# A change to a kernel

A Trainium2 kernel in raw Bass. Each change is traced through the code before it is run; then its result is given, and at the end why.

## The inputs

From the reference program:

~~~python
D_MODEL = 1024
BATCH = 1
SEQ = 512
DEPTH = 2
HEAD_DIM = 64
FOURIER_WIDTH = D_MODEL // 4
FOURIER_CH = HEAD_DIM
N_FOURIER_GROUPS = FOURIER_WIDTH // FOURIER_CH
ATTN_WIDTH = D_MODEL // 2
N_Q_HEADS = ATTN_WIDTH // HEAD_DIM
N_KV_HEADS = 2
KV_WIDTH = N_KV_HEADS * HEAD_DIM
MEM_WIDTH = D_MODEL // 4
N_MEM_HEADS = MEM_WIDTH // HEAD_DIM
N_MEM = 256
MIX_WIDTH = FOURIER_WIDTH + ATTN_WIDTH + MEM_WIDTH
IN_WIDTH = FOURIER_WIDTH + ATTN_WIDTH + 2 * KV_WIDTH + MEM_WIDTH
WINDOW = 128
BLOCK = 128
ROPE_THETA = 10000.0
D_FF = -(-8 * D_MODEL // (3 * 256)) * 256
EPS = 1e-6
NEG_INF = -1e30
D_FF_2 = 2816
NORM_EPS = 1e-6
LRU_WIDTH = 512
LRU_HEADS = 8
LRU_HEAD_DIM = LRU_WIDTH // LRU_HEADS
LRU_CONV_WIDTH = 4
LRU_C = 8.0
MLA_HEADS = 8
QK_NOPE_DIM = 64
QK_ROPE_DIM = 32
V_HEAD_DIM = 64
Q_LORA_RANK = 384
KV_LORA_RANK = 256
Q_BLOCK = 128
CONV_CH = 512
CONV_WIDTH = 31
N_BRANCH = 3
IN_A = 2 * LRU_WIDTH
IN_B = Q_LORA_RANK + KV_LORA_RANK + QK_ROPE_DIM
def setup_inputs(seed=0):
    out = dict(first_inputs(seed))
    for name, value in second_inputs(seed + 1).items():
        if name != "x":
            out[name + "_2"] = value
    return out
def setup_inputs(seed=0):
    import zlib
    import numpy as np
    out = dict(_drawn_inputs(seed))
    spreads = {}
    factors = {'sink': 8.0,
     'ffn1_norm_2': 8.0,
     'mix_norm_2': 4.463,
     'lru_conv_b_2': 2.886,
     'lru_b_gate_2': 25.369,
     'q_norm_2': 8.0,
     'kv_norm_2': 8.0,
     'conv_dw_b_2': 20.977,
     'conv_ln_g_2': 64.0,
     'conv_ln_b_2': 64.0,
     'conv_b_out_2': 47.665,
     'ffn2_norm_2': 8.0,
     'final_norm_2': 21.48,
     'b_in_2': 2.826}
    for name, (base, spread) in spreads.items():
        noise = np.random.default_rng([zlib.crc32(name.encode()), seed]).standard_normal(out[name].shape)
        drawn = base * np.exp(spread * noise) if base else spread * noise
        out[name] = __import__('jax').numpy.asarray(drawn.astype(out[name].dtype))
    for name, factor in factors.items():
        out[name] = (out[name] * factor).astype(out[name].dtype)
    return out
~~~

## The kernel

This version passes the check below. Parts that the changes do not touch are left out, as marked.

~~~python
from contextlib import ExitStack
import numpy as np
import concourse.bass as bass
from concourse import mybir
F32 = mybir.dt.float32
F32R = mybir.dt.float32r
I32 = mybir.dt.int32
ALU = mybir.AluOpType
ACT = mybir.ActivationFunctionType
P = 128
DEPTH = 2
SEQ = 512
D = 1024
DC = D // P
# ... lines 15 to 19 left out
WINDOW_HEADS = 8
# ... lines 21 to 23 left out
LC = LRU // P
# ... lines 25 to 27 left out
QK = 96
# ... lines 29 to 36 left out
MASKED = -1e30
# ... lines 38 to 48 left out
    at, columns = 0, {}
# ... lines 50 to 54 left out
    at = -(-at // P) * P
# ... lines 56 to 74 left out
CONSTS = {}
def constants():
# ... lines 77 to 80 left out
        CONSTS[name] = (sum(p.shape[1] for p in parts), a.shape[1])
# ... lines 82 to 84 left out
    causal = np.where(i[None, :] <= i[:, None], 0.0, MASKED)
# ... lines 86 to 90 left out
    before = np.where(i[None, :] >= i[:, None], 0.0, MASKED)
# ... lines 92 to 119 left out
    def one(self, name, by=1):
        self.n[name] = self.n.get(name, 0) + by
        return by
# ... lines 123 to 127 left out
    def next(self, name, by=1):
        self.one(name, by)
        return self.now(name)
# ... lines 131 to 170 left out
def two_blocks(nc, t, out):
    columns, n_param_tiles = param_columns()
# ... lines 173 to 181 left out
    xT = place("xT", [P, DC, SEQ])
# ... lines 183 to 187 left out
    ident = place("ident", [P, P])
    ones = place("ones", [P, P])
    rot96 = place("rot96", [P, QK])
    causal = place("causal", [P, SEQ])
    freq = place("freq", [P, 2])
    params = place("params", [P, n_param_tiles * P])
    stats = place("stats", [P, 4, 32])
    sinks = place("sinks", [P, DEPTH * WINDOW_HEADS])
    minus_sinks = place("minus_sinks", [P, DEPTH * WINDOW_HEADS])
# ... lines 197 to 215 left out
    rows = place("rows", [P, n_param_tiles, P], at=REGION_A)
    out_tok = place("out_tok", [P, TC, D], at=REGION_A)
    REGION_B = top[0]
    h_hi = place("h_hi", [P, FC, SEQ], F32R)
    h_lo = place("h_lo", [P, FC, SEQ], F32R)
    x_tok = place("x_tok", [P, TC, D], at=REGION_B)
# ... lines 222 to 239 left out
    A11, A12, A21, A22 = ((slice(0, 4), 0), (slice(4, 8), 0), (slice(0, 4), 1), (slice(4, 8), 1))
# ... lines 241 to 249 left out
        at = {"S1": 2 * slot, "S4": 2 * slot + 1, "A22": 4}[name]
# ... lines 251 to 255 left out
        at = ("S1", "S4").index(name)
# ... lines 257 to 275 left out
        at = b1[0]
        b1[0] += 4 * int(np.prod(shape[1:]))
        assert b1[0] <= top[0]
        return place(name, shape, dt, at=at)
# ... lines 280 to 293 left out
    c1 = {name: in_b("c_" + name, [P, CONSTS[name][1]])
# ... lines 295 to 324 left out
    def window_quads(q, k, v):
        quads = []
        for kv in range(2):
            for b in range(TC):
# ... lines 329 to 335 left out
                quads.append(dict(rows=rows, n=(end - first) * P, vs=vs, sink=4 * kv,
# ... lines 337 to 339 left out
    def memory_quads(q, k, v):
        quads = []
        for pair in range(MEM_HEADS // 2):
            for c in range(2):
# ... lines 344 to 348 left out
                quads.append(dict(rows=rows, n=MEM, vs=vs, sink=None, mask=causal[:, 0:MEM],
                                  out=y_mix[:, 6 + pair, 2 * c * P:2 * (c + 1) * P].rearrange("p (t e) -> p t e", t=2)))
        return quads
    def mla_row(r):
        return slice(r * (r + 1) // 2 * P, (r + 1) * (r + 2) // 2 * P)
    stack = ExitStack()
    with stack:
        G = [stack.enter_context(nc.psum_tensor(f"products{i}", [P, 2, SEQ], F32)) for i in range(2)]
        B4, B5, B6, B7 = (stack.enter_context(nc.psum_tensor(f"small{i}", [P, SEQ], F32)) for i in range(4))
        sems = {}
        def sem(name):
            sems[name] = stack.enter_context(nc.semaphore(name))
            return sems[name]
        raw_loaded = [sem("raw_loaded0"), sem("raw_loaded1")]
        hi_ready = sem("hi_ready")
        lo_ready = sem("lo_ready")
# ... lines 365 to 370 stand in the diff
        sin_done = sem("sin_done")
        x_ready = sem("x_ready")
        src_ready = sem("src_ready")
        ah_ready, al_ready = sem("ah_ready"), sem("al_ready")
# ... lines 375 to 399 left out
        conv_done, mean_ready, centred, ln_ready = (sem(n) for n in ("conv_done", "mean_ready", "centred", "ln_ready"))
        gate_ready, merged_ready = sem("gate_ready"), sem("merged_ready")
        gain_loaded, tok_copied, x_added = sem("gain_loaded"), sem("tok_copied"), sem("x_added")
# ... lines 403 to 409 stand in the diff
            return params[0:last, l * step + first + c:l * step + first + c + 1]
        row_order = (3, 2, 1, 0)
        score_banks = [B4[:], B5[:], B6[:], B7[:]]
# ... lines 413 to 432 left out
        def token_banks(p):
            return ([G[p][:, 0, :], G[p][:, 1, :], G[1 - p][:, 0, :], G[1 - p][:, 1, :]], [B4[:], B5[:], B6[:], B7[:]])
# ... lines 435 to 441 left out
        def w_bank(pair):
            return (B4, B5)[pair][:, 0:HALF]
# ... lines 444 to 452 left out
            return rs_b[:, v % 2 * HALF:(v % 2 + 1) * HALF]
        def wide(ap, n):
            return ap.unsqueeze(1).broadcast_to([ap.shape[0], n, ap.shape[-1]])
# ... lines 456 to 462 stand in the diff
            def unit(*parts):
                s = c.unit % 2
                c.unit += 1
                assert len(parts) == 2
                sp.wait_ge(lo_ready, c.next("lo_ready"))
                c.apart(sp)
                for w, l, row, nk, first, n, at in parts:
                    sp.dma_start(
# ... lines 471 to 481 left out
            def ffn(w1, w2, l, label):
                tall(w1, l, 0)
                tall(w1, l, FF)
                for i in c.turns(sp, 1, FF // (2 * P), PER_TURN["ffn_in"], "ffn_in"):
# ... lines 486 to 490 left out
                for i in c.turns(sp, 0, 2, PER_TURN["ffn_out"], "ffn_out"):
# ... lines 492 to 504 left out
            for l in range(DEPTH):
# ... lines 506 to 525 left out
                for i in c.turns(sp, 0, 2, PER_TURN["w_out"], "w_out"):
# ... lines 527 to 529 left out
            for t_ in range(TC):
                for half in range(2):
                    sp.wait_ge(final_ready, 2 * t_ + half + 1)
                    tokens, channels = slice(t_ * P, (t_ + 1) * P), slice(half * SEQ, (half + 1) * SEQ)
                    sp.dma_start(out[0, tokens, channels], out_tok[:, t_, channels]).then_inc(stored, 16)
            sp.wait_ge(stored, 2 * TC * 16)
        @block.tensor
        def _(pe):
# ... lines 538 to 575 left out
            def by_tokens(hi, lo, halves, before, last_stage=False):
# ... lines 577 to 604 left out
                def turn(i, t):
                    return pe.transpose(banks[i][:, t * P:(t + 1) * P], y_tok[:, t, i * P:(i + 1) * P], ident[:])
# ... lines 607 to 632 left out
            def spread_groups(totals, banks):
                for bank, total in zip(banks, totals):
                    pe.wait_ge(diag_ready, c.next("diag_ready"))
                    pe.matmul(bank, ones[:], total, start=True, stop=True).then_inc(sum_ready, 1)
# ... lines 637 to 639 left out
            def seven():
# ... lines 641 to 643 left out
                for v, name in SEVEN_ORDER:
# ... lines 645 to 679 left out
                    for k in range(4):
                        cut, part = slice(k * P, (k + 1) * P), slice(k * HALF, (k + 1) * HALF)
# ... lines 682 to 693 left out
            def x_by_tokens(first):
                for m in range(first, first + 4):
# ... lines 696 to 698 left out
                    for j in range(4):
                        mm = pe.transpose((B4, B5, B6, B7)[m % 4][:, j * P:(j + 1) * P],
                                          xT[:, 4 * half + j, t * P:(t + 1) * P], ident[:])
                    mm.then_inc(turned, 1)
# ... lines 703 to 725 left out
            def latent_attention():
                for i in range(MLA_HEADS + 2):
# ... lines 728 to 734 left out
                    if i >= 2:
                        h = i - 2
                        out = mla_out[h // 2 % 2][h % 2 * HEAD:(h % 2 + 1) * HEAD, :]
                        def turn(kb):
                            for r in range(kb, TC):
                                at = mla_row(r).start + kb * P
                                mm = pe.transpose(turn_bank(kb)[:, (r - kb) * P:(r - kb + 1) * P],
                                                  mla_prob[h % 3][:, at:at + P], ident[:])
# ... lines 743 to 757 left out
                                turn(kb + 2)
                c.one("m_ready")
                c.one("o_used", 2)
# ... lines 761 to 769 stand in the diff
                    mm = pe.transpose((B4, B5)[i % 2][:, tc * P:(tc + 1) * P], x_tok[:, tc, i * P:(i + 1) * P], ident[:])
                mm.then_inc(turned, 1)
            pe.wait_ge(rows_loaded, c.next("rows_loaded", 16 * len(row_loads)))
# ... lines 773 to 778 stand in the diff
                    if i == 0:
                        pe.wait_ge(mem_loaded, c.next("mem_loaded", 16))
                    else:
                        pe.wait_ge(swap_copied, c.next("swap_copied"))
                    for j in range(4):
                        mm = pe.transpose(B6[:, j * P:(j + 1) * P],
                                          mem_tok[:, j % 2, (2 * i + j // 2) * P:(2 * i + j // 2 + 1) * P], ident[:])
# ... lines 786 to 793 left out
                def keys(j):
                    for bank, name in ((B4, f"dup{j}"), (B5, f"rot_k{j}")):
                        if j:
                            pe.wait_ge(rot_used, c.next("rot_used"))
                        pe.matmul(bank[:], c1[name][:], zkv[:, 0, :], start=True, stop=True).then_inc(rot_ready, 1)
                first_pair = c.group % 2
                def first_keys():
# ... lines 801 to 804 left out
                    for j in range(TC):
                        mm = pe.transpose(B6[:, j * P:(j + 1) * P], zkv[:, 1, j * P:(j + 1) * P], ident[:])
# ... lines 807 to 821 left out
                for i in range(2):
                    pe.wait_ge(rot_used, c.next("rot_used"))
                    pe.matmul((B4, B5)[i][:], c1["rot_q"][:], qT[:, i, :], start=True, stop=True).then_inc(rot_ready, 1)
# ... lines 825 to 864 left out
                def fill(i, part):
# ... lines 866 to 871 left out
                    elif i == 6 and part == 0:
                        pe.wait_ge(fill_read, c.next("fill_read"))
                        for j in range(4):
                            mm = pe.transpose(fill_bank[:, j * P:(j + 1) * P],
                                              vmT[:, j % 2, (j // 2) * P:(j // 2 + 1) * P], ident[:])
# ... lines 877 to 891 left out
                for i in range(len(quads) + 1):
# ... lines 893 to 905 left out
                    if i:
                        qd = quads[i - 1]
                        blocks = qd["n"] // P
                        def turn(j):
                            tiles = prob[:, (i - 1) % 2, :, :]
                            for r in range(4):
                                mm = pe.transpose(turn_bank(n_turned + j)[:, r * P:(r + 1) * P], tiles[:, r, j * P:(j + 1) * P], ident[:])
# ... lines 913 to 939 left out
                spread_groups(totals[:2], (B4[:], B5[:]))
# ... lines 941 to 949 left out
            for l in range(DEPTH):
# ... lines 951 to 964 left out
                for i in range(LC):
# ... lines 966 to 968 left out
                    for j in range(2):
                        pe.matmul((B4, B5, B6, B7)[i % 2 * 2 + j][:], gate_w[:, i, j, :], xa[:, i, :],
# ... lines 971 to 981 left out
                spread_groups(totals, (B4[:], B5[:]))
# ... lines 983 to 987 left out
                pe.matmul(B5[0:QK, :], rot96[0:QK, :], craw[0:QK, 5, :], start=True, stop=True).then_inc(rot_ready, 1)
                all_read_out()
                for h in range(MLA_HEADS):
                    if h >= 2:
                        pe.wait_ge(swap_copied, c.next("swap_copied"))
                    for j in range(TC):
                        mm = pe.transpose((B6, B7)[h % 2][:, j * P:(j + 1) * P], kv_head[:, h, j * P:(j + 1) * P], ident[:])
# ... lines 995 to 997 left out
                def rotated(heads):
                    for h in heads:
                        if h >= 1:
                            pe.wait_ge(rot_used, c.next("rot_used"))
                        pe.matmul((B4, B5)[h % 2][0:QK, :], rot96[0:QK, :], q_head[0:QK, h, :], start=True, stop=True).then_inc(rot_ready, 1)
# ... lines 1003 to 1023 left out
                for j in range(DC // 2):
                    for b in range(2):
                        take_unit()
                        piece([eight(0), eight(UNIT // 2)])
                        if (j, b) == (DC // 2 - 1, 0):
                            pe.wait_ge(conv_done, c.next("conv_done"))
                            for i in range(LC):
                                mm = pe.matmul(B4[:], ones[:], conv[:, i, :], start=i == 0, stop=i == LC - 1)
                            mm.then_inc(mean_ready, 1)
                    take_unit()
                    for b in range(2):
                        piece([four(b * P, 2 * P, ya_hi, ya_lo), four(UNIT // 2 + b * P, 2 * P, yb_hi, yb_lo)])
                        if (j, b) == (DC // 2 - 1, 0):
                            sum_groups([conv_squares[0]], columns=B5[:])
# ... lines 1038 to 1061 left out
        def _(act):
            c = Tally("scalar")
            c.n.update(read_out0=1, read_out1=1, sq_used=1)
            def split_hi():
                s = c.split % 2
                c.split += 1
                act.wait_ge(raw_loaded[s], c.next(f"raw_loaded{s}", 32))
                act.activation(w_hi[:, s, :], raw[:, s, :], ACT.Copy).then_inc(hi_ready, 1)
            def unit_done(pieces=1):
                act.wait_ge(piece_done, c.next("piece_done", pieces))
                split_hi()
# ... lines 1073 to 1080 left out
                c.one(f"read_out{out_name()}")
            def square(src, n=SEQ, at_register=False):
                act.wait_ge(sq_used, c.now("sq_used"))
                if at_register:
# ... lines 1085 to 1098 stand in the diff
                for i in range(DC):
                    if i >= 3:
                        act.wait_ge(sq_used, c.now("sq_used") - 2)
                    act.activation(X[:, (0, 2, 3)[i % 3], :], xT[:, i, :], ACT.Square).then_inc(sq_ready, 1)
                    c.one("sq_used")
            def high_and_square(chunks, gain):
                group_read()
                c.apart(act)
                for i in chunks if gain else ():
                    c.apart(act)
                    act.activation(a_hi[:, i, :], xT[:, i, :], ACT.Copy, scale=col(*gain, i)).then_inc(ah_ready, 1)
                for i in chunks:
                    if i >= 3:
                        act.wait_ge(sq_used, c.now("sq_used") - 2)
                    act.activation(X[:, (0, 2, 3)[i % 3], :], xT[:, i, :], ACT.Square).then_inc(sq_ready, 1)
                    c.one("sq_used")
            def seven():
# ... lines 1116 to 1118 left out
                def half_high(name):
                    act.activation(X_FORMS[name][0], x_sum(name), ACT.Copy).then_inc(half_hi, 1)
                def high_aa(v):
# ... lines 1122 to 1127 left out
                    act.activation(quads_of(w_forms("AA", v, s)[0]), whole, ACT.Copy).then_inc(form_hi, 1)
                def high_sums(name, v, n):
                    act.wait_ge(sums_ready, at["sums_ready"] + 2 * v + n)
                    s = (c.split - 1) % 2
                    act.activation(w_forms(name, v, s)[0], w_pair_sum(name, v, s), ACT.Copy).then_inc(form_hi, 1)
                def high_a22(v):
# ... lines 1134 to 1136 left out
                    act.activation(quads_of(w_form("A22", v, s)[0]), quarter(s, A22), ACT.Copy).then_inc(form_hi, 1)
                def copied(v, name, dst, src):
                    act.wait_ge(seven_done, at["seven_done"] + SEVEN_AT[v, name])
                    act.activation(dst, src, ACT.Copy).then_inc(part_copied, 1)
                def high_of_h(p):
                    act.wait_ge(h_ready, at["h_ready"] + p + 1)
                    act.wait_ge(seven_done, at["seven_done"] + SEVEN_AT[N_SEVEN - 1, LAST_USE[p]])
                    act.activation(h_hi[:, 2 * p:2 * p + 2, :], h_full[:, 2 * p:2 * p + 2, :], ACT.Copy).then_inc(hh_ready, 1)
# ... lines 1145 to 1166 left out
                for v in range(N_SEVEN + 2):
# ... lines 1168 to 1176 left out
                    elif last:
                        act.wait_ge(seven_done, at["seven_done"] + SEVEN_AT[v - 1, "P2"])
                        split_hi()
# ... lines 1180 to 1204 left out
                    if v == N_SEVEN:
                        high_of_h(3)
                        act.wait_ge(seven_done, at["seven_done"] + SEVEN_AT[N_SEVEN - 1, "P2"])
                        split_hi()
# ... lines 1209 to 1212 left out
            def ffn(gain, l, post_norm, between=None, early=False, next_gain=None, squares=True, last=False):
                if not early:
                    operand(gain, l, squares)
# ... lines 1216 to 1234 left out
            def by_tokens(halves):
                for half, (banks, units) in enumerate(zip(token_banks(c.group % 2), halves)):
                    for _ in units[1:]:
                        unit_done()
                    if not half:
                        act.wait_ge(tok_done, c.now("tok_done") + TC)
                        split_hi()
# ... lines 1242 to 1247 left out
            def last_tokens():
                act.dma_start(final_gain[:], t["final_norm_2"].partition_broadcast(P)).then_inc(gain_loaded, 16)
                for half, units in enumerate(FF_UNITS):
                    for u in range(len(units) - 1):
                        act.wait_ge(piece_done, c.next("piece_done"))
                        if not half or u < len(units) - 2:
                            split_hi()
                        for m in {1: range(4), 3: range(4, 2 * TC)}.get(u, ()) if not half else ():
                            act.wait_ge(turned, n_param_tiles + DC + 1 + m)
                            act.activation(out_tok[:, m // 2, m % 2 * SEQ:(m % 2 + 1) * SEQ], (B4, B5, B6, B7)[m % 4][:],
                                           ACT.Copy).then_inc(tok_copied, 1)
                    if not half:
                        act.wait_ge(tok_done, c.now("tok_done") + TC)
                        split_hi()
# ... lines 1262 to 1268 left out
            def latent_attention(leave):
                for i in range(MLA_HEADS + 3):
# ... lines 1271 to 1277 left out
                    for kb in range(TC):
                        if 2 <= i < MLA_HEADS + 2:
                            act.wait_ge(t_ready, c.next("t_ready"))
                            n = (TC - kb) * P
                            act.activation(mla_turned[kb % 2][:, 0:n], turn_bank(kb)[:, 0:n], ACT.Copy).then_inc(pt_ready, 1)
                        if kb == 1 and rows:
                            act.wait_ge(m_ready, c.next("m_ready"))
                        if kb and rows:
                            exponential(rows.pop(0))
                    if rows:
                        exponential(rows.pop(0))
# ... lines 1289 to 1312 stand in the diff
                    act.wait_ge(swap_ready, c.next("swap_ready"))
                    act.activation(memT[:, 2 * i:2 * i + 2, :], B6[:], ACT.Copy).then_inc(swap_copied, 1)
                act.wait_ge(swap_copied, c.next("swap_copied", DC // 2))
                c.apart(act)
                for i in range(DC):
                    act.activation(m_hi[:, i, :], memT[:, i, :], ACT.Copy, scale=col("g_mem", l, i)).then_inc(ah_ready, 1)
# ... lines 1319 to 1322 left out
                act.activation(v_tok[:], B6[:], ACT.Copy).then_inc(swap_copied, 1)
                act.wait_ge(four_ready, c.next("four_ready"))
                act.activation(mf[:], B6[:], ACT.Copy).then_inc(four_copied, 1)
# ... lines 1326 to 1328 left out
                def fourier_copy():
                    act.wait_ge(four_ready, c.next("four_ready"))
                    dst = ab[:, c.fouriers, :] if c.fouriers < TC else y_mix[:, c.fouriers - TC, :]
                    act.activation(dst, fill_bank, ACT.Copy).then_inc(four_copied, 1)
                    c.fouriers += 1
                def turn_copy(n):
                    act.wait_ge(t_ready, c.next("t_ready"))
                    act.activation(turned_quad(n), turn_bank(n), ACT.Copy).then_inc(pt_ready, 1)
                c.fouriers, n_turned = 0, 0
                for i in range(len(quads) + 1):
# ... lines 1339 to 1341 left out
                    if i == 6:
                        act.wait_ge(swap_ready, c.next("swap_ready"))
                        act.activation(vm_tok[:], fill_bank, ACT.Copy).then_inc(swap_copied, 1)
                    if i in (7, 8):
                        fourier_copy()
                    if i < len(quads):
                        qd = quads[i]
                        act.wait_ge(m_ready, c.next("m_ready"))
                        if qd["sink"] is not None:
# ... lines 1351 to 1371 left out
                    if i in (2, 4, 5, 6):
                        act.wait_ge(fill_done, c.next("fill_done", 2))
                        split_hi()
# ... lines 1375 to 1378 left out
                for n, i in enumerate(mix_order):
                    act.wait_ge(src_ready, c.next("src_ready"))
                    act.activation(a_hi[:, i, :], X[:, 2 + n % 2, :], ACT.Copy).then_inc(ah_ready, 1)
# ... lines 1382 to 1384 left out
            def positions():
                act.wait_ge(h_ready, c.now("h_ready"))
                c.apart(act)
                act.dma_start(X[:, 0, :].bitcast(I32), t["positions_2"][0].partition_broadcast(P)).then_inc(
                    pos_loaded, c.one("pos_loaded", 16))
# ... lines 1390 to 1392 left out
            for l in range(DEPTH):
# ... lines 1394 to 1399 left out
                for j in range(4):
# ... lines 1401 to 1403 left out
                    for b in range(2):
                        i = 2 * j + b
                        dst = lru_in[:, i, :] if j < 2 else gelu[:, i - LC, :]
                        act.activation(dst, X[:, 2 + b, :], ACT.Identity if j < 2 else ACT.Gelu_apprx_tanh,
                                       bias=col("b_a", l, i)).then_inc(bias_done, 1)
                for i in range(LC):
                    for j, name in enumerate(("b_r", "b_i")):
                        act.wait_ge(gates_ready, c.next("gates_ready"))
                        c.apart(act)
                        act.activation(sig[:, i, j, :], (B4, B5, B6, B7)[i % 2 * 2 + j][:], ACT.Sigmoid,
# ... lines 1414 to 1452 left out
                for n, i in enumerate(sum(RANKS, ())):
                    act.wait_ge(src_ready, c.next("src_ready"))
                    act.activation(a_hi[:, i, :], X[:, 1 + n % 2, :], ACT.Copy).then_inc(ah_ready, 1)
# ... lines 1456 to 1459 left out
                def take_heads(m, tile, first, end, before=None):
                    for h in range(first, end, 2):
# ... lines 1462 to 1465 left out
                        act.activation(tile[0:m, h:h + 2, :], G[p][0:m], ACT.Copy).then_inc(read_out[p], c.one(f"read_out{p}"))
                    split_hi()
                def high_of_lru(i):
                    act.wait_ge(v_ready, c.next("v_ready"))
                    act.activation(ya_hi[:, i, :], gelu[:, i, :], ACT.Copy).then_inc(ah_ready, 1)
                take_heads(P, kv_head, 0, MLA_HEADS, high_of_lru)
                for h in range(MLA_HEADS):
                    act.wait_ge(swap_ready, c.next("swap_ready"))
                    act.activation(v_head[:, :, h * HEAD:(h + 1) * HEAD],
                                   (B6, B7)[h % 2][:].rearrange("p (t e) -> p t e", t=TC)[:, :, HEAD:P], ACT.Copy).then_inc(swap_copied, 1)
# ... lines 1476 to 1479 left out
                def leave():
                    i = next(pair)
                    act.activation(yb_hi[:, i, :], mla_out[i % 2], ACT.Copy).then_inc(ah_ready, 1)
# ... lines 1483 to 1504 left out
                def merged(j, half):
# ... lines 1506 to 1508 left out
                    act.activation(mg_hi[:, 2 * j:2 * j + 2, :], X[:, 2 * half:2 * half + 2, :], ACT.Copy).then_inc(ah_ready, 1)
                for j in range(0, DC // 2, 2):
                    for half in range(2):
                        unit_done()
                        gate(2 * half, (2 * (j + half) + 2 * DC, 2 * (j + half) + 1 + 2 * DC))
                        if j == 0 and half == 0:
                            for i in range(LC):
# ... lines 1516 to 1520 left out
                                act.activation(yc_hi[:, i, :], conv[:, i, :], ACT.Copy).then_inc(ah_ready, 1)
# ... lines 1522 to 1532 left out
        def _(dve):
# ... lines 1534 to 1536 left out
            def stepped(ins):
                ins.then_inc(dve_step, c.one("dve_step"))
            def split_lo():
                s = c.split % 2
                c.split += 1
                c.one(f"raw_loaded{s}", 32)
                dve.wait_ge(hi_ready, c.next("hi_ready"))
                dve.tensor_tensor(w_lo[:, s, :], raw[:, s, :], w_hi[:, s, :].bitcast(F32), ALU.subtract).then_inc(lo_ready, 1)
# ... lines 1545 to 1554 left out
            def begin_sum():
                stepped(dve.memset(X[:, 1, :], 0.0))
                settled()
# ... lines 1558 to 1586 left out
            def operand():
                for i in range(DC):
                    dve.wait_ge(sq_used, c.now("sq_used"))
                    add_square(tile=(0, 2, 3)[i % 3])
            def low_of(dst, full, hi, signal):
                dve.wait_ge(ah_ready, c.next("ah_ready"))
                dve.tensor_tensor(dst, full, hi.bitcast(F32), ALU.subtract).then_inc(sems[signal], 1)
# ... lines 1594 to 1676 left out
            def last_tokens(scale):
                first, second = token_banks(c.group % 2)
                def add(i, half):
                    dst = out_tok[:, i, half * SEQ:(half + 1) * SEQ]
                    dve.scalar_tensor_tensor(dst, (first, second)[half][i], scale, dst, ALU.mult, ALU.add).then_inc(
# ... lines 1682 to 1686 left out
                def apply(i):
                    dve.wait_ge(pow_done, c.next("pow_done"))
                    for half in range(2):
                        channels = slice(half * SEQ, (half + 1) * SEQ)
                        dve.scalar_tensor_tensor(out_tok[:, i, channels], out_tok[:, i, channels], mean_sq[:, i:i + 1],
                                                 final_gain[:, channels], ALU.mult, ALU.mult).then_inc(final_ready, 1)
# ... lines 1693 to 1716 left out
            def seven(gain, l):
# ... lines 1718 to 1791 left out
                def low_of_h(p):
                    dve.wait_ge(hh_ready, c.next("hh_ready"))
                    two = slice(2 * p, 2 * p + 2)
                    dve.tensor_tensor(h_lo[:, two, :], h_full[:, two, :], h_hi[:, two, :].bitcast(F32),
                                      ALU.subtract).then_inc(hl_ready, c.one("hl_ready"))
                for i in range(N_PLAIN):
# ... lines 1798 to 1819 left out
                    if i == 0:
                        split_lo()
# ... lines 1822 to 1834 left out
                for v in range(N_SEVEN):
                    pair = (first + v) % 2
                    last = v == N_SEVEN - 1
                    if last:
                        split_lo()
# ... lines 1840 to 1865 left out
                split_lo()
# ... lines 1867 to 1870 left out
            def ffn(gain, l, post, scale, between=None, early=False, next_gain=None, squares=True, last=False):
                if not early:
                    begin_sum()
                    operand()
                inverse_rms(rs, D, meanwhile=third_unit)
                seven(gain, l)
# ... lines 1877 to 1883 left out
                if not between:
                    begin_sum()
                for i in range(2):
                    for j in range(2):
                        for u in range(3):
                            piece()
                            split_lo()
                            if between and i == j == 0:
                                between[u]()
                                if u == 2:
                                    begin_sum()
# ... lines 1895 to 1897 left out
                        x2 = xT[:, bass.ds(i * 4 + 2 * j, 2), :]
# ... lines 1899 to 1902 left out
            def latent_attention(leave):
                for i in range(MLA_HEADS + 3):
                    if i < MLA_HEADS:
                        four = slice(4 * i, 4 * i + 4)
                        if i >= 3:
                            dve.wait_ge(t_ready, c.next("t_ready", TC))
                        for r in row_order:
# ... lines 1910 to 1912 left out
                            stepped(dve.tensor_tensor_reduce(
                                mla_prob[i % 3][:, mla_row(r)], score_banks[r][:, 0:n], causal[:, SEQ - n:SEQ],
# ... lines 1915 to 1917 left out
                    if 1 <= i <= MLA_HEADS:
                        h = i - 1
                        four = slice(4 * h, 4 * h + 4)
# ... lines 1921 to 1926 left out
                            scaled_row = dve.tensor_scalar(tile, tile, stats[:, 2, 4 * h + r:4 * h + r + 1], None, ALU.mult)
                        scaled_row.then_inc(p_ready, c.one("p_ready"))
                    if i >= 3 and i % 2 == 0:
                        leave()
# ... lines 1931 to 1938 stand in the diff
                settled()
            def rope_table(quarter):
                two_pi = 2 * np.pi
# ... lines 1942 to 1961 left out
            def lru_decay():
                lam_at = columns["lambda"][0]
                lam = params[:, lam_at:lam_at + DEPTH * LC]
# ... lines 1965 to 1992 left out
            def first_table():
                rope_angles(1)
                rope_table(0.0)
            dve.wait_ge(pool_step, 2)
            dve.memset(rows[:], 0.0).then_inc(rows_zeroed, 1)
            dve.memset(ones[:], 1.0).then_inc(sq_used, c.one("sq_used"))
            dve.memset(tiny[:, 0, :], 0.0).then_inc(read_out[0], c.one("read_out0"))
# ... lines 2000 to 2025 stand in the diff
                inverse_rms(rs, D)
                scaled(zkv[:], group(), rs)
                begin_sum()
# ... lines 2029 to 2035 left out
                split_lo()
                def keys(j):
                    dve.wait_ge(rope_ready, c.now("rope_ready"))
                    dve.wait_ge(rot_ready, c.next("rot_ready", 2))
                    dve.tensor_tensor(kT[:, j, :], B4[:], cosT[:], ALU.mult).then_inc(rot_used, c.one("rot_used"))
                    dve.tensor_tensor(X[:, 2, :], B5[:], sinT[:], ALU.mult).then_inc(rot_used, c.one("rot_used"))
# ... lines 2042 to 2068 left out
                for i in range(MEM // P):
                    last = dve.tensor_scalar(X[:, 1, i * P:(i + 1) * P], ident[:], mean_sq[:, i:i + 1], None, ALU.mult)
# ... lines 2071 to 2073 left out
                split_lo()
# ... lines 2075 to 2077 left out
                queries((B4[:], B5[:]), 0)
                late = group()
                def fill_evict(n):
                    dve.wait_ge(fill_done, c.next("fill_done"))
                    dst = (zfT[:, 0, :], zfT[:, 1, :], zmT[:, 0, :], zmT[:, 1, :],
                           kmT[:, 0, :], kmT[:, 1, :], vmT[:, 0, :], vmT[:, 1, :])[n]
                    width, scales = (SEQ, rs) if n < 4 else (MEM, rs_b)
                    dve.tensor_tensor(dst, fill_bank[:, 0:width], scales[:, 0:width], ALU.mult).then_inc(fill_read, 1)
# ... lines 2086 to 2089 left out
                for i in range(len(quads) + 2):
                    if i < len(quads):
# ... lines 2092 to 2104 left out
                        four = slice(at, at + 4)
                        if qd["sink"] is None:
                            negated = dve.tensor_scalar(stats[:, 3, four], stats[:, 0, four], -HEAD ** -0.5, None, ALU.mult)
                        else:
                            below = minus_sinks[:, bass.ds(l * WINDOW_HEADS + qd["sink"], 4)]
# ... lines 2110 to 2125 left out
                    if i < len(quads):
                        dve.wait_ge(e_ready, c.next("e_ready"))
                        c.apart(dve)
                        if qd["sink"] is not None:
# ... lines 2130 to 2137 left out
                    if i in (2, 4, 5, 6):
                        split_lo()
# ... lines 2140 to 2146 left out
                normalised(y_mix, GROUPS[1:2], [("g_grp", 0)], 2, l, banks=(B5,), summed=True)
# ... lines 2148 to 2150 left out
                ffn("g_pre_ffn", l, "g_post_ffn", None, next_gain=("g_pre_mix", l + 1) if l + 1 < DEPTH else ("ffn1_norm", 0))
            c.one("swap_copied", 2 * 6)
            for l in range(DEPTH):
# ... lines 2154 to 2159 left out
                def conv_taps(count):
                    for _ in range(min(count, len(todo))):
                        i, k = todo.pop(0)
                        w = params[:, bass.ds(l * per31 + (at31 + k * LC + i), 1)]
# ... lines 2164 to 2175 left out
                def short_conv(i):
                    at, per = columns["conv4_w"]
                    for k in reversed(range(LRU_TAPS)):
                        w = params[:, bass.ds(l * per + (at + k * LC + i), 1)]
# ... lines 2180 to 2201 left out
                for j in range(LC):
                    piece()
                    scaled(X[:, 2:4, :], group(), rs)
                    split_lo()
# ... lines 2206 to 2211 left out
                for j in range(4):
                    piece()
                    scaled(X[:, 2:4, :], group(), rs)
                    split_lo()
# ... lines 2216 to 2222 left out
                for j in range(4):
# ... lines 2224 to 2233 left out
                    if j != 2:
                        split_lo()
# ... lines 2236 to 2254 left out
                turn = slice(HEAD, QK)
                dve.wait_ge(rot_ready, c.next("rot_ready"))
                stepped(dve.tensor_tensor(X[turn, 2, :], B5[turn, :], sinT[turn, :], ALU.mult))
# ... lines 2258 to 2265 left out
                for first in range(0, MLA_HEADS, 2):
                    dve.wait_ge(rope_ready, c.now("rope_ready"))
                    for h in (first, first + 1):
                        dve.wait_ge(rot_ready, c.next("rot_ready"))
                        dve.tensor_tensor(X[turn, 2 + h % 2, :], (B4, B5)[h % 2][turn, :], sinT[turn, :],
# ... lines 2271 to 2287 left out
                def centre():
# ... lines 2289 to 2291 left out
                    for i in range(LC):
                        less = dve.scalar_tensor_tensor(conv[:, i, :], B4[:], -1.0 / LRU, conv[:, i, :], ALU.mult, ALU.add)
                    less.then_inc(centred, c.one("centred"))
                for j in range(DC // 2):
                    for b in range(2):
                        piece()
                        scaled(X[:, 2 * b:2 * b + 2, :], group(), rs)
                        split_lo()
# ... lines 2300 to 2304 left out
                    for b in range(2):
# ... lines 2306 to 2313 left out
                        if b:
                            split_lo()
                        if (j, b) == (DC // 2 - 1, 0):
                            group_roots(*every, columns=B5[:])
                    settled()
                for j in range(0, DC // 2, 2):
                    for half in range(2):
# ... lines 2321 to 2323 left out
                        split_lo()
# ... lines 2325 to 2332 left out
                    for half in range(2):
                        piece()
                        p = group()
                        gates, two = X[:, 2 * half:2 * half + 2, :], slice(2 * (j + half), 2 * (j + half) + 2)
# ... lines 2337 to 2342 left out
                        if half:
                            split_lo()
# ... lines 2345 to 2351 left out
                begin_sum()
                for j in range(4):
                    piece()
                    p = group()
                    x2 = xT[:, 2 * j:2 * j + 2, :]
                    taken(dve.tensor_tensor(x2, x2, G[p][:], ALU.add), p)
                    split_lo()
# ... lines 2359 to 2363 left out
        def _(pool):
# ... lines 2365 to 2370 left out
            def inverse_roots(*counts):
                for n in counts:
                    pool.wait_ge(pow_asked, c.next("pow_asked"))
                    pool.tensor_tensor(mean_sq[:, 0:n], mean_sq[:, 0:n], minus_half[:, 0:n], ALU.pow).then_inc(pow_done, 1)
# ... lines 2375 to 2381 stand in the diff
                pool.dma_start(mem_tok[:], t["mem"].rearrange("o (t p) d -> p (o t) d", p=P)).then_inc(mem_loaded, 16)
                inverse_roots(TC)
                for name, tile in c1.items():
                    at, n = CONSTS[name]
                    pool.dma_start(tile[:], t["consts"][:, at:at + n]).then_inc(c1_loaded, 16)
# ... lines 2387 to 2421 left out
def row_copies(t, rows, columns):
    whole = {"g_pre_mix": "g_pre_mix", "g_mem": "g_mem", "g_grp": "g_grp", "g_post_mix": "g_post_mix",
# ... lines 2424 to 2430 left out
    for name, n in counts.items():
        first, step = columns[name]
        if name != "dw_w":
            dst = rows[first % P:first % P + DEPTH * n, first // P, :]
        if name in whole:
            out.append((dst, t[whole[name]].rearrange("l (c p) -> (l c) p", p=P)))
            continue
        if name == "conv4_w":
            out.append((dst, t["lru_conv_w_2"].rearrange("l k (c p) -> (l k c) p", p=P)))
            continue
        if name == "final_norm":
            out.append((dst, t["final_norm_2"].rearrange("(c p) -> c p", p=P)))
            continue
        for l in range(DEPTH):
            at = first + l * step
            dst = rows[at % P:at % P + n, at // P, :]
            if name in biases:
                src = t["b_in_2"][l, biases[name]:biases[name] + n * P].rearrange("(c p) -> c p", p=P)
            elif name == "b_kpe":
                dst = dst[:, 0:QK]
                src = t["b_in_2"][l:l + 1, IN_C - QK:IN_C]
            elif name in ("b_r", "b_i"):
                half = HEAD * (name == "b_i")
                dst = dst.rearrange("c (t e) -> c t e", t=2)
# ... lines 2455 to 2458 left out
            out.append((dst, src))
    return out
_INS = ["x", "mem", "positions", "w_in", "w_fourier", "w_mem_kv", "w_out", "w_ffn_in", "w_ffn_out", "sink",
        "g_pre_mix", "g_mem", "g_grp", "g_post_mix", "g_pre_ffn", "g_post_ffn",
# ... lines 2463 to 2481 left out
~~~

## The check

Each version is built for the chip and then run in the instruction-level simulator with its race detector on. The run must end, and the outputs must be finite and agree with the reference within bounds. A version can fail by a data race, a semaphore race, a deadlock, NaN or inf, wrong values, a read of memory that it has not written, or a refusal by the build. The simulator fills memory that was never written with NaN and refuses most reads of bytes that still belong to an earlier tile.

## Change 1, to the kernel above

~~~diff
--- before.py
+++ after.py
@@ -365,6 +365,7 @@
         piece_done = sem("piece_done")
         read_out = [sem("read_out0"), sem("read_out1")]
         consts_loaded, x_loaded, rows_zeroed = sem("consts_loaded"), sem("x_loaded"), sem("rows_zeroed")
+        ident_loaded = sem("ident_loaded")
         rows_loaded, pos_loaded, turned = sem("rows_loaded"), sem("pos_loaded"), sem("turned")
         turn_copied, angle, table = sem("turn_copied"), sem("angle"), sem("table")
         soft_in, soft_exp, setup_done = sem("soft_in"), sem("soft_exp"), sem("setup_done")
@@ -403,7 +404,7 @@
         final_ready, stored = sem("final_ready"), sem("stored")
         Tally.carrier = sem("wait_carrier")
         row_loads = row_copies(t, rows, columns)
-        n_setup_loads = 5
+        n_setup_loads = 3
         block = stack.enter_context(nc.Block())
         def col(name, l, c, last=P):
             first, step = columns[name]
@@ -456,7 +457,10 @@
         @block.sync
         def _(sp):
             c = Tally("sync")
-            sp.dma_start(x_tok[:], t["x"].rearrange("o (t p) d -> p (o t) d", p=P)).then_inc(x_loaded, 16)
+            for half in range(2):
+                channels = slice(half * SEQ, (half + 1) * SEQ)
+                sp.dma_start(x_tok[:, :, channels],
+                             t["x"].rearrange("o (t p) d -> p (o t) d", p=P)[:, :, channels]).then_inc(x_loaded, 16)
             sp.wait_ge(rows_zeroed, 1)
             for dst, src in row_loads[1::2]:
                 sp.dma_start(dst, src).then_inc(rows_loaded, 16)
@@ -761,9 +765,10 @@
             def all_read_out():
                 for p in range(2):
                     pe.wait_ge(read_out[p], c.now(f"read_out{p}") + 1)
-            pe.wait_ge(consts_loaded, c.next("consts_loaded", 16 * n_setup_loads))
-            pe.wait_ge(x_loaded, 16)
+            pe.wait_ge(ident_loaded, 16)
             for i in range(DC):
+                if i % (DC // 2) == 0:
+                    pe.wait_ge(x_loaded, 16 + i // (DC // 2) * 16)
                 if i >= 2:
                     pe.wait_ge(turn_copied, i - 1)
                 for tc in range(TC):
@@ -773,6 +778,7 @@
             for i in range(DC, DC + n_param_tiles):
                 pe.wait_ge(turn_copied, i - 1)
                 pe.transpose((B4, B5)[i % 2][:, 0:P], rows[:, i - DC, :], ident[:]).then_inc(turned, 1)
+            pe.wait_ge(consts_loaded, c.next("consts_loaded", 16 * n_setup_loads))
             for l in range(DEPTH):
                 full(fresh="al_ready")
                 def memory_tile(i):
@@ -1085,14 +1091,13 @@
                     c.apart(act)
                 act.activation(X[:, 0, 0:n], src, ACT.Square).then_inc(sq_ready, 1)
                 c.one("sq_used")
-            def operand(gain, l, squares=True, late_unit=True):
+            def operand(gain, l, squares=True):
                 for i in range(DC):
                     if squares:
                         act.wait_ge(x_ready, c.next("x_ready"))
                     c.apart(act)
                     act.activation(a_hi[:, i, :], xT[:, i, :], ACT.Copy, scale=col(gain, l, i)).then_inc(ah_ready, 1)
-                if late_unit:
-                    split_hi()
+                split_hi()
                 if squares:
                     squares_of_x()
             def squares_of_x():
@@ -1289,24 +1294,34 @@
                     if i >= 3 and i % 2 == 0:
                         act.wait_ge(o_ready, c.next("o_ready"))
                         leave()
-            act.dma_start(ident[:], t["consts"][:, CONSTS["ident"][0]:CONSTS["ident"][0] + P]).then_inc(consts_loaded, 16)
-            for name, tile in (("rot96", rot96), ("causal", causal), ("freq", freq)):
+            def constant(tile, name, loaded):
                 at, n = CONSTS[name]
-                act.dma_start(tile[:], t["consts"][:, at:at + n]).then_inc(consts_loaded, 16)
-            act.dma_start(sinks[:], t["sink"].rearrange("l h -> (l h)").partition_broadcast(P)).then_inc(consts_loaded, 16)
+                act.dma_start(tile[:], t["consts"][:, at:at + n]).then_inc(loaded, 16)
+            constant(ident, "ident", ident_loaded)
             act.dma_start(X[:, 0, :].bitcast(I32), t["positions"][0].partition_broadcast(P)).then_inc(pos_loaded, c.one("pos_loaded", 16))
+            constant(freq, "freq", pos_loaded)
+            c.one("pos_loaded", 16)
             act.wait_ge(rows_zeroed, 1)
             for dst, src in row_loads[0::2]:
                 act.dma_start(dst, src).then_inc(rows_loaded, 16)
+            constant(rot96, "rot96", consts_loaded)
+            constant(causal, "causal", consts_loaded)
+            act.dma_start(sinks[:], t["sink"].rearrange("l h -> (l h)").partition_broadcast(P)).then_inc(consts_loaded, 16)
             def sine(table):
                 act.wait_ge(angle, c.next("angle"))
                 act.activation(table[:], X[:, 3, :], ACT.Sin).then_inc(sin_done, c.one("sin_done"))
+            def turned_copy(dst, bank, i):
+                act.wait_ge(turned, i + 1)
+                act.activation(dst, bank, ACT.Copy).then_inc(turn_copied, 1)
+            for i in range(DC):
+                turned_copy(xT[:, i, :], (B4, B5)[i % 2][:], i)
             sine(sinT)
+            for i in range(DC, DC + n_param_tiles):
+                turned_copy(params[:, (i - DC) * P:(i - DC + 1) * P], (B4, B5)[i % 2][:, 0:P], i)
+            split_hi()
             sine(cosT)
-            split_hi()
-            split_hi()
             for l in range(DEPTH):
-                operand("g_pre_mix", l, late_unit=l > 0)
+                operand("g_pre_mix", l)
                 unit_done()
                 group_skipped()
                 for i in range(DC // 2):
@@ -1931,8 +1946,8 @@
                 c.one("t_ready", 3 * TC)
                 dve.wait_ge(t_ready, c.now("t_ready"))
                 dve.wait_ge(p_ready, c.now("p_ready"))
-            def rope_angles(column):
-                dve.wait_ge(pos_loaded, c.next("pos_loaded", 16))
+            def rope_angles(column, loads=1):
+                dve.wait_ge(pos_loaded, c.next("pos_loaded", 16 * loads))
                 stepped(dve.tensor_copy(X[:, 1, :], X[:, 0, :].bitcast(I32)))
                 settled()
                 stepped(dve.tensor_scalar(X[:, 1, :], X[:, 1, :], freq[:, column:column + 1], None, ALU.mult))
@@ -2000,26 +2015,20 @@
             dve.memset(tiny[:, 4, :], 0.0).then_inc(read_out[1], c.one("read_out1"))
             for s in range(2):
                 dve.memset(raw[:, s, :], 0.0).then_inc(lo_ready, 1)
-            for i in range(DC):
-                dve.wait_ge(turned, i + 1)
-                dve.tensor_copy(xT[:, i, :], (B4, B5)[i % 2][:]).then_inc(turn_copied, 1)
-            dve.wait_ge(consts_loaded, c.next("consts_loaded", 16 * n_setup_loads))
-            stepped(dve.tensor_scalar(minus_sinks[:], sinks[:], -1.0, None, ALU.mult))
-            rope_angles(0)
+            rope_angles(0, 2)
             rope_table(0.0)
             rope_table(0.25)
-            for i in range(DC, DC + n_param_tiles):
-                dve.wait_ge(turned, i + 1)
-                dve.tensor_copy(params[:, (i - DC) * P:(i - DC + 1) * P], (B4, B5)[i % 2][:, 0:P]).then_inc(turn_copied, 1)
             dve.wait_ge(turn_copied, DC + n_param_tiles)
             dve.memset(tiny[:, 1, :], 0.0).then_inc(x_ready, c.one("x_ready", DC))
             split_lo()
-            split_lo()
             for l in range(DEPTH):
-                begin_sum()
                 if l == 0:
                     for i in range(DC):
                         lows_of_x(i, "g_pre_mix", l)
+                    split_lo()
+                    dve.wait_ge(consts_loaded, c.next("consts_loaded", 16 * n_setup_loads))
+                    stepped(dve.tensor_scalar(minus_sinks[:], sinks[:], -1.0, None, ALU.mult))
+                begin_sum()
                 operand()
                 piece()
                 split_lo()
@@ -2375,7 +2384,7 @@
             pool.memset(minus_half[:], -0.5).then_inc(pool_step, 1)
             pool.memset(mean_sq[:], 1.0).then_inc(pool_step, 1)
             pool.wait_ge(pool_step, 2)
-            pool.wait_ge(x_loaded, 16)
+            pool.wait_ge(x_loaded, 32)
             for l in range(DEPTH):
                 pool.wait_ge(x_ready, c.next("x_ready", DC))
                 c.apart(pool)
~~~

### Trace

1. Hunks in order.
 - 365: new semaphore `ident_loaded`.
 - 403: `n_setup_loads` goes from 5 to 3.
 - 456: the load of `x_tok` [128, 4, 1024] becomes two sync DMAs over channels 0:512 and 512:1024, each adding 16 to `x_loaded`.
 - 761, 773: PE waits on `ident_loaded`, then on `x_loaded` at 16 (i=0) and 32 (i=4); its `consts_loaded` wait moves behind the params transposes.
 - 1085: `operand` always calls `split_hi`.
 - 1289: constants are reordered over `ident_loaded`, `pos_loaded` and `consts_loaded`; ScalarE takes over the copies out of B4/B5 into `xT` and `params`; one `split_hi` goes.
 - 1931: `rope_angles(column, loads=1)`.
 - 2000: VectorE loses those copies; `split_lo`, `minus_sinks` and `begin_sum` move.
 - 2375: Pool waits for `x_loaded` at 32.

2. `ident_loaded`: one DMA, `constant(ident, "ident", ident_loaded)`, adds 16; PE waits for 16. One producer and a full count close it. VectorE reads `ident[:]` later in `tensor_scalar(X[:, 1, ...], ident[:], ...)`, with its old `consts_loaded` wait no longer covering ident. It waits on `turn_copied` at `DC + n_param_tiles`, which follows ScalarE copies that follow PE transposes that followed `ident_loaded`, so that chain orders it.

3. `consts_loaded`: rot96, causal and sinks add 3 × 16 = 48, and PE and VectorE each wait for 48 through their own tallies. Only the total is awaited, so the order of completion does not matter. VectorE waits for 48 before `minus_sinks`; PE waits for 48 before the layers, where rot96 is used.

4. `pos_loaded`: positions and freq add 32, and `rope_angles(0, 2)` waits for 32 before reading `X[:, 0, :]` and `freq`. ScalarE tallies 16 in the DMA line and 16 in `c.one("pos_loaded", 16)`. The first `positions()` later adds 16, and the first `rope_angles(1)` waits for 48. Again only complete totals are awaited, and the third DMA is issued far later, behind `h_ready`.

5. `x_loaded`: the writer lines are `for half in range(2): ... sp.dma_start(x_tok[:, :, channels], ...).then_inc(x_loaded, 16)`. No wait stands between the two trips, so both DMAs are in flight together. PE at i=0 executes `pe.wait_ge(x_loaded, 16 + 0)`, then transposes `x_tok[:, tc, 0:128]`, which belongs to the first DMA. At i=3 it reads channels 384:512, still the first half. At i=4 it waits for 32 and reads 512:640; at i=7, 896:1024.

6. Does 16 prove that the first half landed? A DMA's 16 is made of one increment from each participating SDMA engine when all 16 take part. The Trainium skill's DMA page says the engines finish independently and that two DMAs in flight on one semaphore can fill each other's count, so a wait for 16·(k+1) can pass before DMA k has fully landed. Here the partition dimension of 128 spreads each copy over 16 engines. Suppose engine 15 is late with the first half while engine 0 has finished both: 15 increments of the first DMA plus one of the second make 16. The wait passes while the first half's rows on engine 15 are still unwritten.

7. Does issue order on sync save it? The same page says completion is not FIFO per issuing engine, and nothing orders DMAs across the 16 engines. The following `sp.wait_ge(rows_zeroed, 1)` comes after both issues and concerns other bytes. `ident_loaded` concerns only ident. No printed line makes the second issue wait for the first DMA. So the threshold 16 can be met by increments of either DMA: the suspicion stands, as a wait that different increments can meet.

8. The wait at 32 for i=4, and Pool's `pool.wait_ge(x_loaded, 32)`, need all increments of both DMAs, so those two are sound.

9. B4/B5 exchange: PE at i=2 waits `turn_copied` ≥ 1, and ScalarE's copy 0 frees B4; at i=7 it waits for 6. At i=8 it waits for 7, at the last i for i−1. Each `turned_copy` waits `turned` ≥ i+1. The operands are a PSUM read and an SBUF write by ScalarE, legal for that engine. The bank alternation holds.

10. Deadlock in setup? ScalarE makes eight copies, then `sine(sinT)` waits for `angle`. VectorE reaches `rope_angles(0, 2)` after its memsets and needs only the position and freq DMAs, issued before ScalarE's `rows_zeroed` wait, which VectorE's rows memset releases. PE's params transposes need `rows_loaded` and then ScalarE's copies after the sine. The body of `rope_table` is left out, but `sine(cosT)` comes after `split_hi`, which needs only `raw_loaded[0]` from sync. No cycle is visible.

11. Split counts: formerly two `split_hi` with none in layer 0's `operand`; now one plus one in `operand`, total 2. VectorE does one `split_lo`, then eight `lows_of_x`, then the second; ScalarE's eight `a_hi` writes precede its second split. `x_ready` is released by the VectorE memset after `turn_copied`, so these orders agree. `begin_sum` still precedes VectorE's `operand`; the body of `lows_of_x` is left out.

12. Weighing: the partial wait on `x_loaded` is the first consumer wait on x and comes at the start of PE's program. Its structure is wrong whatever the timing, since unordered increments on one semaphore meet an intermediate threshold. The detector should report it as a semaphore race; a resulting unordered read of `x_tok` would be the same fault seen as a data race. All the other places close on printed lines or show no fault. The forecast is failure by a semaphore race on `x_loaded`.

Verdict before the run: it fails with a semaphore race (chance of passing: 6 in 100).

### Result

The version failed with a semaphore race.

~~~text
SemaphoreRace: PE (I-1185) waits for semaphore $108 x_loaded >= 16, which can be met by SP (I-146) (incremented it to 16) and also by SP (I-147) (incremented it to 32): on hardware the wait may pass after either.
~~~

## Trying a fix

Steps 5 to 7 found this fault. PE (I-1185) waits for `x_loaded` >= 16, while SP (I-146) and SP (I-147), the two half loads, are in flight together and raise the count to 16 and 32; either can supply increments. Each half needs its own semaphore.

~~~diff
--- before.py
+++ after.py
@@ -367,4 +367,5 @@
         consts_loaded, x_loaded, rows_zeroed = sem("consts_loaded"), sem("x_loaded"), sem("rows_zeroed")
         ident_loaded = sem("ident_loaded")
+        x_halves = (x_loaded, sem("x_loaded1"))
         rows_loaded, pos_loaded, turned = sem("rows_loaded"), sem("pos_loaded"), sem("turned")
         turn_copied, angle, table = sem("turn_copied"), sem("angle"), sem("table")
@@ -461,5 +462,5 @@
                 channels = slice(half * SEQ, (half + 1) * SEQ)
                 sp.dma_start(x_tok[:, :, channels],
-                             t["x"].rearrange("o (t p) d -> p (o t) d", p=P)[:, :, channels]).then_inc(x_loaded, 16)
+                             t["x"].rearrange("o (t p) d -> p (o t) d", p=P)[:, :, channels]).then_inc(x_halves[half], 16)
             sp.wait_ge(rows_zeroed, 1)
             for dst, src in row_loads[1::2]:
@@ -769,5 +770,5 @@
             for i in range(DC):
                 if i % (DC // 2) == 0:
-                    pe.wait_ge(x_loaded, 16 + i // (DC // 2) * 16)
+                    pe.wait_ge(x_halves[i // (DC // 2)], 16)
                 if i >= 2:
                     pe.wait_ge(turn_copied, i - 1)
@@ -2385,5 +2386,6 @@
             pool.memset(mean_sq[:], 1.0).then_inc(pool_step, 1)
             pool.wait_ge(pool_step, 2)
-            pool.wait_ge(x_loaded, 32)
+            for half_loaded in x_halves:
+                pool.wait_ge(half_loaded, 16)
             for l in range(DEPTH):
                 pool.wait_ge(x_ready, c.next("x_ready", DC))
~~~

Each semaphore now has one DMA that adds 16 and waits for exactly 16, so no wait can be met by the other half. PE takes the second semaphore at i=4, and Pool waits for both. One semaphore is added. The remaining risk is a second fault in the moved setup work, where `lows_of_x` and `rope_table` are left out; the printed waits give no sign of one, so a pass is likely. Chance of passing: 84 in 100.

The patched version passed the check.

The run confirms that separate semaphores remove the fault, and the check showed no second one; the version was not run on a chip. The patch cures the fault: each wait for 16 has a single producer. It gives up no overlap: both half loads are still issued together, and PE can still begin on the first half. The words "Each half needs its own semaphore" are too strict: a wait for 32 before i=0, or a wait on the first load before the second is issued, would also answer the message, at the cost of that overlap. The two waits that replace Pool's sound wait for 32 were not tested alone.

## Why change 1 failed

The deciding rule is in the Trainium skill's DMA page: each DMA engine posts its own increment, completion is not FIFO per issuing engine, and DMAs in flight on one semaphore can fill each other's count. Before the change, one DMA alone incremented `x_loaded`. A chip could be harmed too: PE could transpose stale rows of `x_tok`. The page records such stale partitions on trn2 in one test program; no chip run of this kernel is shown.

The trace in hindsight. Steps 5 to 7 decided the case and hold: no wait between the two issues, an intermediate threshold that both DMAs can fill, and nothing on sync that orders the halves. Step 8 is right that 32 needs both DMAs. Recounted: 3 × 16 = 48 on `consts_loaded`, 32 then 48 on `pos_loaded`, `turn_copied` at 1, 6 and 7 for i=2, 7 and 8, and two high splits before and after; all agree. Steps 10 and 11 leaned on left-out bodies (`rope_table`, `lows_of_x`); the patched version keeps those lines and passed, so their doubts are settled for the simulator only. The trace named no second fault, and the run showed none.

To carry over. When one load is split into several DMAs on one semaphore and a consumer waits for less than the total, check whether each increment that the wait does not count is ordered after the wait, or after the increments that it counts. If it is ordered after neither, wait for the total, or put the increments that are not counted on another semaphore.
